# A change to a kernel

A Trainium2 kernel in Tile for eight cores. Each change is traced through the code before it is run; then its result is given, and at the end why.

## The inputs

From the reference program:

~~~python
D_MODEL = 4096
BATCH = 1
SEQ = 256
DEPTH = 1
PLE_DIM = 256
HEAD_DIM = 128
D_MIX = D_MODEL
D_GDN = D_MIX // 2
D_ATT = D_MIX - D_GDN
GDN_V_HEADS = D_GDN // HEAD_DIM
GDN_K_HEADS = GDN_V_HEADS // 2
GDN_KEY_DIM = GDN_K_HEADS * HEAD_DIM
CONV_WIDTH = 5
CONV_DIM = 2 * GDN_KEY_DIM + D_GDN
GDN_CHUNK = 64
ATT_HEADS = D_ATT // HEAD_DIM
DILATED_PATTERNS = ((128, 1), (512, 4), (2048, 16))
ROPE_THETA = 10000.0
LN_EPS = 1e-5
RMS_EPS = 1e-6
NEG_INF = -1e30
SPLITS = (GDN_KEY_DIM, GDN_KEY_DIM, D_GDN, D_GDN, 2 * GDN_V_HEADS, 2 * GDN_V_HEADS,
          D_ATT, D_ATT, D_ATT, D_ATT)
N_IN = sum(SPLITS)
SPLIT_POINTS = tuple(int(c) for c in np.cumsum(SPLITS)[:-1])
kernel_name = 'hybrid_gdn_dilated_attention_encoder_layer'
_first_inputs = setup_float32
_narrow_inputs = setup_float32
~~~

The reference program's inputs, by name, type and shape, before any split over the cores:

~~~text
x: bfloat16 [1, 256, 4096]
p: bfloat16 [1, 1, 256, 256]
w_in: bfloat16 [1, 4096, 14400]
conv_w: bfloat16 [1, 5, 4096]
a_log: bfloat16 [1, 2, 16]
dt_bias: bfloat16 [1, 2, 16]
gdn_norm_w: bfloat16 [1, 128]
w_out: bfloat16 [1, 4096, 4096]
ln1_g: bfloat16 [1, 4096]
ln1_b: bfloat16 [1, 4096]
w_ple_gate: bfloat16 [1, 4096, 4096]
w_ple_up: bfloat16 [1, 256, 4096]
ln2_g: bfloat16 [1, 4096]
ln2_b: bfloat16 [1, 4096]
~~~

## The kernel

This version passes the check below. Parts that the changes do not touch are left out, as marked.

~~~python
import numpy as np
import ml_dtypes
import concourse.bass as bass
import concourse.tile as tile
from concourse import mybir
F32 = mybir.dt.float32
BF = mybir.dt.bfloat16
ACT = mybir.ActivationFunctionType
OP = mybir.AluOpType
AX = mybir.AxisListType
NC = 8
S = 256
D = 4096
KT = 32
ALPHA = 2.0 ** 0.25
LN_EPS = 1e-5
O_Q, O_K, O_V, O_Z, O_A = 0, 1024, 2048, 4096, 6144
O_QB, O_KB, O_VB, O_ZB = 6208, 8256, 10304, 12352
def input_shard_spec():
    w8 = ("core_a", "core_b", "hbm")
    return {
        "a_log": (None, None, w8),
        "dt_bias": (None, None, w8),
        "w_out": (None, None, w8),
        "w_ple_gate": (None, None, w8),
        "w_ple_up": (None, None, w8),
    }
def _consts():
# ... lines 29 to 42 left out
    for d in range(2):
        st = (j < i) if d == 0 else (j > i)
        parts += [st & bd32, -1.0 * (st & bd64 & ~bd32), -1.0 * (st & ~bd64)]
    cb = np.concatenate([np.asarray(p, np.float32) for p in parts], axis=1).astype(bf)
# ... lines 47 to 63 left out
def kernel(tc: tile.TileContext, ins: dict, outs: list) -> None:
# ... lines 65 to 69 left out
    sel_d = nc.inline_tensor(sel_np, name="csel")
    id_d = nc.inline_tensor(id_np, name="cid")
    x, p, w_in, conv_w = ins["x"], ins["p"], ins["w_in"], ins["conv_w"]
    groups = [list(range(NC))]
    pid = nc.sync.partition_id()
    pidv = nc.vector.partition_id()
    from contextlib import ExitStack
    with ExitStack() as es:
        cp = es.enter_context(tc.sbuf_pool(name="const", bufs=1))
        wp = es.enter_context(tc.sbuf_pool(name="w", bufs=9))
        sp = es.enter_context(tc.sbuf_pool(name="work", bufs=1))
        pa = es.enter_context(tc.psum_pool(name="pa", bufs=2))
        pb = es.enter_context(tc.psum_pool(name="pb", bufs=4))
        pc = es.enter_context(tc.psum_pool(name="pc", bufs=2))
        def psa(shape, dt=F32):
            return pa.tile(shape, dt, name="acc", tag="acc")
        def psb(shape, dt=F32):
            return pb.tile(shape, dt, name="tmp", tag="tmp")
        def psc(shape, dt=F32):
            return pc.tile(shape, dt, name="att", tag="att")
        share = {"yall": ("xtok", 1), "gall": ("xtok", 1), "ofin": ("xT", 1), "tt": ("E", 1), "ah": ("Pm", 1), "t2": ("upo", 1),
                 "abw": ("E", 1), "abx": ("A1", 1), "xo": ("A0", 1), "tb": ("A1", 1), "tq": ("A2", 1), "cols0": ("P21", 2), "cols1": ("P21", 2), "rows0": ("P20", 2), "rows1": ("P20", 2), "wrm": ("wrm", 1), "gb4": ("gb4", 1), "t2b": ("ex", 2),
                 "t2t": ("pT", 1), "fin": ("zbs", 1),
                 "rstd": ("Pt0", 2), "nmr": ("Pt0", 2), "s1r2": ("Pt1", 2), "s1ga": ("Pt1", 2),
                 "mu": ("P20", 2), "var": ("P20", 2), "s2r2": ("P21", 2), "s2ga": ("P21", 2),
                 "rs": ("oT2", 1), "pTt": ("vT", 1),
                 "k2": ("k2", 1)}
        def st(shape, dt, name):
            tag, bufs = share.get(name, (name, 1))
            return sp.tile(shape, dt, name=name, tag=tag, bufs=bufs)
        ident_t = cp.tile([128, 128], BF, name="ident")
        nc.scalar.dma_start(out=ident_t[:], in_=id_d[:, :])
        ident = ident_t[:]
        one1 = cp.tile([128, 1], BF, name="one1")
        nc.vector.memset(one1[:], 1.0)
        wrm = cp.tile([128, 512], BF, name="wrm")
        nc.vector.memset(wrm[:], 0.0)
        def warm(t, n):
            for _ in range(n):
                last = nc.tensor.matmul(t[:], wrm[:, 0:128], wrm[:], start=True, stop=True)
            return last
        warm(psc([128, 512]), 7)
        xtok = st([128, 2, D], BF, "xtok")
        xv = x[0].rearrange("(b t) d -> t b d", t=128)
        def wchunk():
            return wp.tile([128, 4128], BF, name="wt", tag="wt")
        class W:
            def __init__(self, offs, width, parts=2):
                self.t = []
                for hf in range(2):
                    t = wchunk()[:, 0:4096].rearrange("p (k c) -> p k c", c=256)
                    self.t.append(t)
                self.offs, self.width, self.kk = offs, width, KT // parts
                self.parts = parts
            def load(self, i, only=None):
                k0 = i * self.kk
                t = self.t[k0 // 16]
                for n, o in enumerate(self.offs):
                    if only is not None and n != only:
                        continue
                    nc.sync.dma_start(
                        out=t[:, k0 % 16:k0 % 16 + self.kk, n * self.width:(n + 1) * self.width],
                        in_=w_in[0, k0 * 128:(k0 + self.kk) * 128, bass.ds(o, self.width)].rearrange("(k p) c -> p k c", p=128))
            def all(self):
                for i in range(self.parts):
                    self.load(i)
                return self
            def __call__(self, k, sl):
                return self.t[k // 16][:, k % 16, sl]
        w_v = W([pid * 256 + O_V], 256, parts=4)
        w_qk = W([pid * 128 + O_K, pid * 128 + O_Q], 128)
        for qd in range(4):
            nc.sync.dma_start(out=xtok[:, :, qd * 1024:(qd + 1) * 1024], in_=xv[:, :, qd * 1024:(qd + 1) * 1024])
            w_v.load(qd)
            if qd == 0:
                abw = st([128, 4, 64 + S], BF, "abw")
                wab, xs = abw[:, :, 0:64], abw[:, :, 64:64 + S]
                xo = st([128, 2, 512], BF, "xo")
                nc.sync.dma_start(out=xo[:], in_=xv[:, :, bass.ds(pid * 512, 512)])
                nc.sync.dma_start(out=wab, in_=w_in[0, bass.ds(pid * 512, 512), O_A:O_A + 64].rearrange("(k p) c -> p k c", p=128))
        cwr = st([5, 512], BF, "cwr")
# ... lines 151 to 157 left out
        cb = cp.tile([128, cb_np.shape[1]], BF, name="cb")
# ... lines 159 to 164 left out
        adt = st([128, 2, 4], BF, "adt")
        nc.gpsimd.dma_start(out=adt[:, 0, :], in_=ins["a_log"][0].rearrange("a b -> (a b)").partition_broadcast(128))
        nc.gpsimd.dma_start(out=adt[:, 1, :], in_=ins["dt_bias"][0].rearrange("a b -> (a b)").partition_broadcast(128))
        nwr = st([1, 128], BF, "nwr")
        nc.gpsimd.dma_start(out=nwr[:], in_=ins["gdn_norm_w"][:, :])
        lnr = st([64, 128], BF, "lnr")
        nc.gpsimd.dma_start(out=lnr[0:32, :], in_=ins["ln1_g"][0, :].rearrange("(k p) -> k p", p=128))
        nc.gpsimd.dma_start(out=lnr[32:64, :], in_=ins["ln1_b"][0, :].rearrange("(k p) -> k p", p=128))
        w_qb = W([pid * 256 + O_QB], 256).all()
        cf = cp.tile([128, cf_np.shape[1]], F32, name="cf")
# ... lines 175 to 177 left out
        xT = st([128, KT, S], BF, "xT")
        acc_v = [psa([128, S]) for _ in range(2)]
        for qd in range(4):
            for g in range(qd * 2, qd * 2 + 2):
                t = psb([128, 4, S], BF)
                for kk in range(4):
                    for b in range(2):
                        nc.tensor.transpose(t[:, kk, b * 128:(b + 1) * 128], xtok[:, b, (g * 4 + kk) * 128:(g * 4 + kk + 1) * 128], ident)
                if g % 2 == 0:
                    nc.vector.tensor_copy(xT[:, g * 4:(g + 1) * 4, :], t[:])
                else:
                    nc.scalar.copy(xT[:, g * 4:(g + 1) * 4, :], t[:])
            if qd == 1:
                t = psb([128, 4, S], BF)
                for kk in range(4):
                    for b in range(2):
                        nc.tensor.transpose(t[:, kk, b * 128:(b + 1) * 128], xo[:, b, kk * 128:(kk + 1) * 128], ident)
                nc.vector.tensor_copy(xs, t[:])
                abp = psb([128, 2, 64])
                for b in range(2):
                    for k in range(4):
                        nc.tensor.matmul(abp[:, b, :], xs[:, k, b * 128:(b + 1) * 128], wab[:, k, :], start=(k == 0), stop=(k == 3))
                abx = st([128, 2, NC, 16], F32, "abx")
                for b in range(2):
                    nc.vector.tensor_copy(abx[:, 0, :, b * 8:(b + 1) * 8].rearrange("p r (c h) -> p r c h", h=2), abp[:, b, :].rearrange("p (c r h) -> p r c h", r=NC, h=2))
                with tc.collective(replica_groups=groups, shared_outs=[abx[:, 1]], sems=1) as cc:
                    (recv,) = cc.sems
                    inc = cc.remote_dma_broadcast_einops(abx[:, 1], abx[:, 0], remote_sem=recv, rearrange="R p S f -> S p R f")
                    cc.wait_inc(recv, inc, acquire=[abx[:, 1]])
            for c in range(2):
                for k in range(qd * 8, qd * 8 + 8):
                    nc.tensor.matmul(acc_v[c][:], w_v(k, slice(c * 128, (c + 1) * 128)), xT[:, k, :], start=(k == 0), stop=(k == KT - 1))
        cwT = st([128, 4, 5], F32, "cwT")
        t = psb([128, 4, 8], BF)
        for n in range(4):
            nc.tensor.transpose(t[:, n, 0:5], cwr[:, n * 128:(n + 1) * 128], ident[0:5, 0:5])
        nc.vector.tensor_copy(cwT[:], t[:, :, 0:5])
        def proj_fm(wt, c):
            a = psa([128, S])
            for k in range(KT):
                nc.tensor.matmul(a[:], wt(k, slice(c * 128, (c + 1) * 128)), xT[:, k, :], start=(k == 0), stop=(k == KT - 1))
            return a
        ea = st([128, 4], F32, "ea")
# ... lines 221 to 225 left out
        def conv_silu(n, a):
            raw = sp.tile([128, S + 4], F32, name="raw", tag="raw", bufs=3)
            nc.gpsimd.memset(raw[:, 0:2], 0.0)
            nc.gpsimd.memset(raw[:, S + 2:S + 4], 0.0)
            rawc = nc.scalar.copy(raw[:, 2:S + 2], a[:])
            cv = sp.tile([128, S], F32, name="cv", tag="cv", bufs=2)
            nc.vector.tensor_scalar(cv[:], raw[:, 0:S], cwT[:, n, 0:1], None, OP.mult)
            for tp in range(1, 5):
                nc.vector.scalar_tensor_tensor(cv[:], raw[:, tp:tp + S], cwT[:, n, tp:tp + 1], cv[:], OP.mult, OP.add)
            th = sp.tile([128, S], F32, name="th", tag="th", bufs=2)
            nc.scalar.activation(th[:], cv[:], ACT.Tanh, scale=0.5)
            nc.vector.scalar_tensor_tensor(dsts[n], th[:], 1.0, cv[:], OP.add, OP.mult)
            return rawc.ins
        conv_silu(2, acc_v[0])
        conv_silu(3, acc_v[1])
        k_raw = conv_silu(1, proj_fm(w_qk, 0))
        abr = st([128, 2, 8], F32, "abr")
        nc.vector.tensor_reduce(abr[:].rearrange("p b f -> p (b f)"), abx[:, 1].rearrange("p r f -> p f r"), AX.X, OP.add)
        spi = st([128, 2, 8], F32, "spi")
        abv = abr[:].rearrange("p b (c h) -> p b c h", h=2)
        spv = spi[:].rearrange("p b (c h) -> p b c h", h=2)
        dtb = adt[:, 1, :].rearrange("p (d h) -> p d h", h=2)
        nc.vector.tensor_tensor(spv[:, :, 0:2, :], abv[:, :, 0:2, :], dtb.unsqueeze(1).to_broadcast([128, 2, 2, 2]), OP.add)
        nc.vector.tensor_scalar(spv[:, :, 2:4, :], abv[:, :, 2:4, :], -1.0, None, OP.mult)
        spe = st([128, 16], F32, "spe")
        spf = spi[:].rearrange("p b c -> p (b c)")
        with tc.issue_after(k_raw):
            nc.scalar.activation(spe[:], spf, ACT.Abs)
        nc.scalar.activation(spe[:], spe[:], ACT.Exp, scale=-1.0)
        lnin = st([128, 18], F32, "lnin")
        nc.vector.tensor_scalar(lnin[:, 0:16], spe[:], 1.0, None, OP.add)
        k2 = st([128, S], BF, "k2")
        nc.vector.tensor_tensor(k2[:], kT_[:], kT_[:], OP.mult)
        ssk = psb([128, 2])
        for b in range(2):
            nc.tensor.matmul(ssk[:, b:b + 1], k2[:, b * 128:(b + 1) * 128], one1[:], start=True, stop=True)
        nc.vector.tensor_scalar(lnin[:, 16:18], ssk[:], 4e-6, None, OP.add)
        lno = st([128, 18], F32, "lno")
# ... lines 264 to 275 left out
        def silu2(a, dst):
            zz = sp.tile([128, S], F32, name="zz", tag="raw", bufs=3)
            nc.scalar.activation(zz[:], a[:], ACT.Tanh, scale=0.5)
            nc.vector.scalar_tensor_tensor(dst, zz[:], 1.0, a[:], OP.add, OP.mult)
# ... lines 280 to 285 left out
        for blkj in range(2):
            for d in range(2):
                F = d
# ... lines 289 to 306 left out
        E = st([128, 4, 2, S], BF, "E")
        for hd in range(4):
            d = hd // 2
            gr = psb([128, S])
            F = d
# ... lines 312 to 318 left out
            ex = sp.tile([128, 2, S], F32, name="ex", tag="ex", bufs=2)
# ... lines 320 to 335 left out
        A = [st([128, 4, 2, 128], BF, f"A{n}") for n in range(3)]
        AFS = st([128, 4, 128], BF, "AFS")
        Pm = st([128, 4, 4, 128], BF, "Pm")
        for d in range(2):
            for n in range(3):
                km = sp.tile([128, 2, 128], BF, name="km", tag="km", bufs=4)
# ... lines 342 to 346 left out
            kqm = sp.tile([128, 2, 128], BF, name="kqm", tag="km", bufs=4)
            nc.gpsimd.tensor_tensor(kqm[:], kq[:, 0:4:3, :], (up if d == 0 else lo).unsqueeze(1).to_broadcast([128, 2, 128]), OP.mult)
            for h in range(2):
                hd = d * 2 + h
                F = d
# ... lines 352 to 356 left out
        def evac(o, i, e=None):
            if (cp_eng[0] if e is None else e) % 2 == 0:
                nc.vector.tensor_copy(o, i)
            else:
                nc.scalar.copy(o, i)
            cp_eng[0] += 1
        P = A[0]
        Pc, Pt, Xc = [None] * 2, [None] * 2, [None] * 2
        for b in range(2):
# ... lines 366 to 369 left out
            Pt[b] = sp.tile([128, 4, 128], BF, name="Pt", tag=f"Pt{b}", bufs=2)
            evac(Pt[b][:], t[:], b)
            Xc[b] = sp.tile([128, 4, 128], BF, name="Xc", tag=f"X{b}", bufs=2)
            for hd in range(4):
                nc.gpsimd.tensor_tensor(Xc[b][:, hd, :], ident, Pc[b][hd], OP.subtract)
        for lv in range(4):
            last = lv == 3
            for b in range(2):
# ... lines 378 to 380 left out
                Pt2 = sp.tile([128, 4, 128], BF, name="Pt", tag=f"Pt{b}", bufs=2)
                evac(Pt2[:], t1[:], b)
                if not last:
# ... lines 384 to 386 left out
                    P2 = sp.tile([128, 4, 128], BF, name="P2", tag=f"P2{b}", bufs=2)
# ... lines 388 to 390 left out
            for b in range(2):
# ... lines 392 to 394 left out
                X2 = sp.tile([128, 4, 128], BF, name="Xc", tag=f"X{b}", bufs=2)
                nc.vector.tensor_tensor(X2[:], t3[:], Xc[b][:], OP.add)
                Xc[b] = X2
        X = Xc
        def bl(hd, half):
            return half if hd < 2 else 1 - half
        def newv(nm):
            return sp.tile([128, 2, 128], BF, name=nm, tag="vv", bufs=8)
        class Stream:
            def __init__(self, d):
                self.d = d
            def mm(self, lhs, rhs, t=None, start=True, stop=True):
                if t is None:
                    t = psb([128, 2, 128])
                for h in range(2):
                    nc.tensor.matmul(t[:, h, :], lhs(self.d * 2 + h), rhs(h), start=start and h == 0, stop=stop and h == 1, skip_group_check=True)
                return t
            def ev(self, t, nm, o=None):
                if o is None:
                    o = newv(nm)
                if self.d == 0:
                    nc.vector.tensor_copy(o[:], t[:])
                else:
                    nc.scalar.copy(o[:], t[:])
                return lambda h: o[:, h, :]
        SS = [Stream(0), Stream(1)]
        dd = range(2)
        def t64(half, rhs, nm, outs=(None, None)):
            xl = lambda hd: X[bl(hd, half)][:, hd, :]
            t = [SS[d].mm(xl, rhs[d], stop=False) for d in dd]
            z = [SS[d].ev(t[d], "z") for d in dd]
            t2 = [SS[d].mm(lambda hd: A[1][:, hd, bl(hd, half), :], z[d]) for d in dd]
            r = [SS[d].ev(t2[d], "r") for d in dd]
            for d in dd:
                SS[d].mm(xl, r[d], t[d], start=False)
            return [SS[d].ev(t[d], nm, outs[d]) for d in dd]
        def minus(rhs, lhs, z, nm):
            t = [SS[d].mm(lambda hd: ident, rhs[d], stop=False) for d in dd]
            for d in dd:
                SS[d].mm(lhs, z[d], t[d], start=False)
            return [SS[d].ev(t[d], nm) for d in dd]
        def t128(half, rhs, nm):
            z = t64(half, rhs, "z64")
            dv = minus(rhs, lambda hd: A[2][:, hd, bl(hd, half), :], z, "d")
            o = st([128, 4, 128], BF, nm)
            return o, t64(half, dv, nm, [o[:, 0:2, :], o[:, 2:4, :]])
# ... lines 441 to 443 left out
        yS, _ = t128(1, rS, "yS")
        w_kb = W([pid * 256 + O_KB], 256).all()
        w_vb = W([pid * 256 + O_VB], 256).all()
        w_zb = W([pid * 256 + O_ZB], 256).all()
        def wfull(src):
            ts = []
            for n in range(4):
                t = wchunk()[:, 0:4096].rearrange("p (k c) -> p k c", c=512)
                nc.sync.dma_start(out=t, in_=src[0, n * 1024:(n + 1) * 1024, :].rearrange("(k p) c -> p k c", p=128))
                ts.append(t)
            return ts
# ... lines 455 to 465 left out
        sel = cp.tile([16, 256], F32, name="sel")
        nc.sync.dma_start(out=sel[:], in_=sel_d[:, :])
        wg = wfull(ins["w_ple_gate"])
        gb4 = st([128, 2, 512], BF, "gb4")
        for n in range(4):
            for j in range(4):
                nc.sync.dma_start(out=gb4[32 * j + n:32 * j + n + 1, :, :], in_=ins["ln2_g" if n < 2 else "ln2_b"][0:1, :].rearrange("o (a j e) -> o j a e", j=4, e=512)[:, j])
        nwT = st([128, 1], F32, "nwT")
        gT = st([128, 64], F32, "gT")
        t = psb([128, 66], BF)
        nc.tensor.transpose(t[:, 0:64], lnr[:], ident[0:64, 0:64])
        nc.vector.tensor_copy(gT[:], t[:, 0:64])
        t = psb([128, 2], BF)
        nc.tensor.transpose(t[:, 0:1], nwr[:], ident[0:1, 0:1])
        nc.vector.tensor_scalar(nwT[:], t[:, 0:1], 0.5, None, OP.mult)
        op_ = psb([128, 2, S])
        for h in range(2):
            Pv = lambda hd: Pm[:, hd, :, :].rearrange("p (b c) i -> p b (c i)", b=2)
            nc.tensor.matmul(op_[:, h, :], yF[:, h, :], Pv(h)[:, 0, :], start=True, stop=False)
            nc.tensor.matmul(op_[:, h, :], yF[:, 2 + h, :], Pv(2 + h)[:, 1, :], start=False, stop=False)
            nc.tensor.matmul(op_[:, h, 128:256], yS[:, h, :], Pv(h)[:, 1, 128:256], start=False, stop=False)
            nc.tensor.matmul(op_[:, h, 0:128], yS[:, 2 + h, :], Pv(2 + h)[:, 0, 0:128], start=False, stop=True)
        oT = st([128, 2, S], F32, "oT")
        nc.vector.tensor_copy(oT[:], op_[:])
        o2 = st([128, 2, S], BF, "o2")
        nc.scalar.activation(o2[:], oT[:], ACT.Square)
        ms = psb([128, 2, S])
        for h in range(2):
            nc.tensor.matmul(ms[:, h, :], ones, o2[:, h, :], start=True, stop=False)
            nc.tensor.matmul(ms[:, h, :], ones, q2[:], start=False, stop=True)
        rs = st([128, 2, S], F32, "rs")
        nc.vector.tensor_scalar(rs[:], ms[:], 1.0 / 128, 512e-6 * 4e-6, OP.mult, OP.add)
        nc.scalar.activation(rs[:], rs[:], ACT.Ln)
        nc.scalar.activation(rs[:], rs[:], ACT.Exp, scale=-0.5)
        on = st([128, 2, S], F32, "on")
        nc.vector.scalar_tensor_tensor(on[:], oT[:], nwT[:], rs[:], OP.mult, OP.mult)
        yall = st([128, 2, NC, 2, S], BF, "yall")
        def gather(dst, src):
            with tc.collective(replica_groups=groups, shared_outs=[dst], sems=1) as cc:
                (recv,) = cc.sems
                inc = cc.remote_dma_broadcast_einops(dst, src, remote_sem=recv, repeat="R p f -> S p R f")
                cc.wait_inc(recv, 16, acquire=[dst])
        yg = st([128, 2, S], BF, "yg")
        nc.vector.tensor_tensor(yg[:], on[:], zs[:], OP.mult)
        gather(yall[:, 0].rearrange("p r h s -> p r (h s)"), yg[:].rearrange("p h s -> p (h s)"))
        qr = st([128, 2, S], BF, "qr")
        kr = st([128, 2, S], BF, "kr")
        for (wt, dst, cs, sn) in ((w_qb, qr, cosq, sinq), (w_kb, kr, cosk, sink)):
            for h in range(2):
                a = proj_fm(wt, h)
                rb = sp.tile([128, S], BF, name="rb", tag="rb", bufs=2)
                nc.scalar.copy(rb[:], a[:])
                t = psc([128, S])
                nc.tensor.matmul(t[:], rotm, rb[:], start=True, stop=True)
                c1 = sp.tile([128, S], F32, name="c1", tag="cv", bufs=2)
                nc.vector.tensor_tensor(c1[:], a[:], cs, OP.mult)
                c2 = sp.tile([128, S], F32, name="c2", tag="th", bufs=2)
                nc.vector.tensor_tensor(c2[:], t[:], sn, OP.mult)
                nc.vector.tensor_tensor(dst[:, h, :], c1[:], c2[:], OP.add)
        vb = st([128, 2, 256], BF, "vb")
        for b in range(2):
            a = psa([128, 256])
            for k in range(KT):
                nc.tensor.matmul(a[:], xT[:, k, b * 128:(b + 1) * 128], w_vb(k, slice(0, 256)), start=(k == 0), stop=(k == KT - 1))
            nc.scalar.copy(vb[:, b, :], a[:])
        mx = st([128, 4], F32, "mx")
# ... lines 532 to 536 left out
        for h in range(2):
            for qt in range(2):
                n = h * 2 + qt
                t = psc([128, S])
                nc.tensor.matmul(t[:], qr[:, h, qt * 128:(qt + 1) * 128], kr[:, h, :], start=True, stop=True)
                lg = sp.tile([128, S], F32, name="lg", tag="lg", bufs=4)
                nc.vector.tensor_tensor_reduce(lg[:], t[:], amask[:, qt * 256:(qt + 1) * 256], 1.0, -3e38, OP.add, OP.max, mx[:, n:n + 1])
                nc.vector.tensor_scalar(nmx[:, n:n + 1], mx[:, n:n + 1], -1.0, None, OP.mult)
                e = sp.tile([128, S], BF, name="e", tag="e", bufs=4)
                nc.scalar.activation(e[:], lg[:], ACT.Exp, bias=nmx[:, n:n + 1], accum_out=den[:, n:n + 1])
                nc.vector.reciprocal(rden[:, n:n + 1], den[:, n:n + 1])
                nc.vector.tensor_scalar(e[:], e[:], rden[:, n:n + 1], 0.5, OP.mult, OP.mult)
                es_.append(e)
        for h in range(2):
            t = psc([128, 2, S], BF)
            for qt in range(2):
                for b in range(2):
                    nc.tensor.transpose(t[:, b, qt * 128:(qt + 1) * 128], es_[h * 2 + qt][:, b * 128:(b + 1) * 128], ident)
            evac(pT[:, h], t[:])
        pTt = st([128, 2, S], BF, "pTt")
        t = psb([128, 2, S], BF)
        for kk in range(2):
            for b in range(2):
# ... lines 560 to 565 left out
        for h in range(2):
            t = psc([128, S])
            for b in range(2):
                nc.tensor.matmul(t[:], vb[:, b, h * 128:(h + 1) * 128], pT[:, h, b, :], start=(b == 0), stop=(b == 1))
# ... lines 570 to 572 left out
        for c in range(4):
            t = psb([128, S])
            for kk in range(2):
                nc.tensor.matmul(t[:], wup[:, kk, c * 128:(c + 1) * 128], pTt[:, kk, :], start=(kk == 0), stop=(kk == 1))
            nc.scalar.mul(upT[:, c, :], t[:], 0.5)
        g2T = st([128, 32], BF, "g2T")
        t = psb([128, 32], BF)
        nc.tensor.transpose(t[:], g2r[:], ident[0:32, 0:32])
        nc.vector.tensor_copy(g2T[:], t[:])
# ... lines 582 to 587 left out
        nc.vector.tensor_copy(bo[:], gT[:, bass.ds(pidv * 4 + 32, 4)])
        accs = [psa([128, S]) if n < 2 else psb([128, S]) for n in range(4)]
        for hf in (0, 1):
            for c in range(4):
                for k in range(16):
                    nc.tensor.matmul(accs[c][:], wo[hf * 2 + k // 8][:, k % 8, c * 128:(c + 1) * 128], yall[:, hf, k // 2, k % 2, :], start=(hf == 0 and k == 0), stop=(hf == 1 and k == 15))
        tt = st([128, 4, S], F32, "tt")
        tb = st([128, 4, S], BF, "tb")
        tq = st([128, 4, S], BF, "tq")
        uall = []
        for hp in range(2):
            ub = sp.tile([128, 2, 258], BF, name="ub", tag="ub", bufs=2)
            for c2 in range(2):
                c = hp * 2 + c2
                nc.vector.scalar_tensor_tensor(tt[:, c, :], xT[:, bass.ds(pidv * 4 + c, 1), :].rearrange("p a s -> p (a s)"), ALPHA, accs[c][:], OP.mult, OP.add)
                nc.scalar.mul(ub[:, c2, 2:258], tt[:, c, :], go[:, c:c + 1])
                nc.gpsimd.tensor_copy(ub[:, c2, 0:1], go[:, c:c + 1])
                nc.gpsimd.tensor_copy(ub[:, c2, 1:2], bo[:, c:c + 1])
            ua = wchunk()[:].rearrange("p (r f) -> p r f", r=NC)
            uall.append(ua.rearrange("p r (h s) -> p r h s", h=2))
            if hp == 0:
                gather(ua, ub[:].rearrange("p h s -> p (h s)"))
        oh = st([128, 3], BF, "oh")
        nc.gpsimd.memset(oh[:], 0.0)
        nc.gpsimd.memset(oh[:, 1:2], 1.0)
        r = psb([2, S])
        for c in range(4):
            nc.vector.tensor_copy(tb[:, c, :], tt[:, c, :])
            nc.scalar.activation(tq[:, c, :], tt[:, c, :], ACT.Square)
            for n, src in enumerate((tb, tq)):
                nc.tensor.matmul(r[:], oh[:, 1 - n:3 - n], src[:, c, :], start=(n == 0 and c == 0), stop=(n == 1 and c == 3))
        rows2 = st([2, S], F32, "s1r2")
        nc.vector.tensor_copy(rows2[:], r[:])
        ga = st([16, S], F32, "s1ga")
        with tc.collective(replica_groups=groups, shared_outs=[ua, ga[:]], sems=2) as cc:
            rc0, rc1 = cc.sems
            cc.remote_dma_broadcast_einops(ua, ub[:].rearrange("p h s -> p (h s)"), remote_sem=rc0, repeat="R p f -> S p R f")
            cc.remote_dma_broadcast_einops(ga[:], rows2[:], remote_sem=rc1, repeat="R p f -> S (R p) f")
            cc.wait_inc(rc0, 16, acquire=[ua])
            cc.wait_inc(rc1, 16, acquire=[ga[:]])
        ga_ = st([128, 4], F32, "ga_")
        ba_ = st([128, 4], F32, "ba_")
        nc.vector.tensor_scalar(ga_[:], go[:], ALPHA, None, OP.mult)
        nc.vector.tensor_scalar(ba_[:], bo[:], ALPHA, None, OP.mult)
        for c in range(4):
            nc.scalar.mul(tt[:, c, :], tt[:, c, :], ga_[:, c:c + 1])
        ohd = st([128, 3], BF, "ohd")
        nc.gpsimd.memset(ohd[:], 1.0 / D)
        nc.gpsimd.memset(ohd[:, 0:1], -1.0 / D)
        gacc = [psc([128, 258]) if n < 2 else psa([128, 258]) for n in range(4)]
        def gate_mm(hp, c, sl=slice(0, 258)):
            for r in range(NC):
                for h in range(2):
                    k = r * 4 + hp * 2 + h
                    mm = nc.tensor.matmul(gacc[c][:, sl], wg[k // 8][:, k % 8, c * 128:(c + 1) * 128], uall[hp][:, r, h, sl], start=(hp == 0 and r == 0 and h == 0), stop=(hp == 1 and r == 7 and h == 1), skip_group_check=True)
            return mm
        gate_mm(0, 0)
        gate_mm(0, 1)
        stp = psb([128, 2, S])
        for n in range(2):
            sel_mm = nc.tensor.matmul(stp[:, n, :], sel[:, n * 128:128 + n * 128], ga[:], start=True, stop=True)
        mu = st([128, S], F32, "mu")
        nc.vector.tensor_copy(mu[:], stp[:, 0, :])
        var = st([128, S], F32, "var")
        nc.vector.tensor_tensor(var[:], mu[:], mu[:], OP.mult)
        nc.vector.tensor_tensor(var[:], stp[:, 1, :], var[:], OP.subtract)
        nc.vector.tensor_scalar(var[:], var[:], 0.0, LN_EPS, OP.max, OP.add)
        rstd = st([128, S], F32, "rstd")
        nc.scalar.activation(rstd[:], var[:], ACT.Ln)
        nc.scalar.activation(rstd[:], rstd[:], ACT.Exp, scale=-0.5)
        nmr = st([128, S], F32, "nmr")
        nc.vector.scalar_tensor_tensor(nmr[:], mu[:], -1.0, rstd[:], OP.mult, OP.mult)
        ah = st([128, 4, S], F32, "ah")
        ah_ops = {}
        for c in range(4):
            ml = sp.tile([128, S], F32, name="ml", tag="cv", bufs=2)
            nc.scalar.activation(ml[:], nmr[:], ACT.Identity, scale=ga_[:, c:c + 1], bias=ba_[:, c:c + 1])
            nc.vector.tensor_tensor(ah[:, c, :], tt[:, c, :], rstd[:], OP.mult)
            (nc.vector if c == 0 else nc.gpsimd).tensor_tensor(ah[:, c, :], ah[:, c, :], ml[:], OP.add)
        HALF = [slice(0, 128), slice(128, 256)]
        ITEMS = [(0, slice(0, 256)), (1, slice(0, 256)), (2, slice(0, 256)), (3, HALF[0]), (3, HALF[1])]
        t2bt = st([128, 4, S], BF, "t2b")
        t2b = [t2bt[:, c, sl] for c, sl in ITEMS]
        last = {}
        def q(fn, *a, **kw):
            eng = fn.__self__
            with ExitStack() as o:
                if eng in last:
                    o.enter_context(tc.issue_after(last[eng]))
                r = fn(*a, **kw)
            last[eng] = r.ins
            return r
        V, A, T = nc.vector, nc.scalar, nc.tensor
        with tc.issue_after(sel_mm.ins):
            gate_mm(0, 2)
            gate_mm(0, 3)
            for c in range(3):
                gate_mm(1, c)
            gate_mm(1, 3, slice(0, 130))
            last[T] = gate_mm(1, 3, slice(130, 258)).ins
        gallt = st([128, 4, NC * S], BF, "gall")
        gall = [gallt[:, n].rearrange("p (r s) -> p r s", r=NC) for n in range(3)]
        gall += [gallt[:, 3, n * 1024:(n + 1) * 1024].rearrange("p (r s) -> p r s", r=NC) for n in range(2)]
        st2t = psb([128, 2, 4])
        st2 = [st2t[:, b, 0:3] for b in range(2)]
        dmy = psb([128, 512])
        def dummies(n):
            for _ in range(n):
                q(T.matmul, dmy[:], wrm[:, 0:128], wrm[:], start=True, stop=True)
        dummies(3)
        sall = [st([128, NC, 3], F32, f"sall{b}") for b in range(2)]
        sloc = [st([128, 3], F32, f"sloc{b}") for b in range(2)]
        cols = [st([128, 128], BF, f"cols{b}") for b in range(2)]
        for b in range(2):
            nc.gpsimd.memset(cols[b][:], 0.0)
        cgb, hb, gps, tqs = {}, {}, {}, {}
        def p1a(n):
            c, sl = ITEMS[n]
            if n < 4:
                cgb[c] = sp.tile([128, 2], F32, name="cgb", tag="cgb", bufs=2)
                q(V.tensor_copy, cgb[c][:], gacc[c][:, 0:2])
                hb[c] = sp.tile([128, 1], F32, name="hb", tag="hb", bufs=2)
                nc.gpsimd.tensor_scalar(hb[c][:], cgb[c][:, 1:2], 0.5, None, OP.mult)
            gps[n] = sp.tile([128, S], F32, name="gp", tag="lg", bufs=4)[:, 0:sl.stop - sl.start]
            q(V.tensor_tensor, gps[n], gacc[c][:, 2 + sl.start:2 + sl.stop], rstd[:, sl], OP.mult)
        def p1b(n):
            c, sl = ITEMS[n]
            q(V.scalar_tensor_tensor, gps[n], nmr[:, sl], cgb[c][:, 0:1], gps[n], OP.mult, OP.add)
            q(A.activation, gps[n], gps[n], ACT.Tanh, bias=hb[c][:], scale=0.5)
        def p2(n):
            c, sl = ITEMS[n]
            q(V.scalar_tensor_tensor, gps[n], gps[n], 1.0, upT[:, c, sl], OP.add, OP.mult)
            q(V.tensor_tensor, t2b[n], gps[n], ah[:, c, sl], OP.add)
            tqs[n] = sp.tile([128, S], BF, name="t2q", tag="e", bufs=4)[:, 0:sl.stop - sl.start]
        def sq(n):
            q(A.activation, tqs[n], t2b[n], ACT.Square)
        def stats(n):
            c, sl = ITEMS[n]
            for b in range(2):
                if HALF[b].start < sl.start or HALF[b].stop > sl.stop:
                    continue
                ts_ = slice(HALF[b].start - sl.start, HALF[b].stop - sl.start)
                for src, m in ((t2b[n], slice(0, 2)), (tqs[n], slice(2, 3))):
                    q(T.matmul, st2[b][:, m], src[:, ts_], ohd[:, m], start=c == 0 and b == 0 and m.start == 0, stop=c == 3 and b == 1 and m.start == 2, skip_group_check=True)
        p1a(0)
        p1b(0)
        for n in range(3):
            p1a(n + 1)
            p2(n)
            p1b(n + 1)
            sq(n)
        p1a(4)
        p1b(4)
        p2(3)
        sq(3)
        p2(4)
        sq(4)
        ofin = st([128, 2, D], BF, "ofin")
        NPRE = 6
        aps = {}
        def pre(n, cs=range(4)):
            b, r = divmod(n, NC)
            if n not in aps:
                aps[n] = (psa, psc, psa, psc, psb, psb, psa, psc, psa, psc, psb, psb, psb, psa, psc, psa)[n]([128, 4, 128])
            for c in cs:
                lhsT = gall[c][:, r, HALF[b]] if c < 3 else gall[3 + b][:, r, :]
                q(T.matmul, aps[n][:, c, :], lhsT, dg[:, r * 4 + c, :], start=c == 0, stop=False, skip_group_check=True)
        ss = [st([128, 3], F32, f"ss{b}") for b in range(2)]
        v2 = [st([128, 1], F32, f"v2{b}") for b in range(2)]
        sd = [st([128, 1], F32, f"sd{b}") for b in range(2)]
        r2 = [st([128, 1], F32, f"rr2{b}") for b in range(2)]
        rows = [st([128, 128], BF, f"rows{b}") for b in range(2)]
        def chain_a(b):
            q(V.tensor_reduce, ss[b][:], sall[b][:].rearrange("p r k -> p k r"), AX.X, OP.add)
            cv = cols[b][:].rearrange("p (j k) -> p k j", k=32)
            nmu, mu2, msq = ss[b][:, 0:1], ss[b][:, 1:2], ss[b][:, 2:3]
            q(V.scalar_tensor_tensor, v2[b][:], nmu, mu2, msq, OP.mult, OP.add)
            q(V.tensor_copy, cv[:, 0, :], nmu.to_broadcast([128, 4]))
            q(V.tensor_scalar, v2[b][:], v2[b][:], 0.0, LN_EPS, OP.max, OP.add)
            q(V.tensor_tensor, cv[:, 1, :], nmu.to_broadcast([128, 4]), cv[:, 0, :], OP.subtract)
        def chain_b(b):
            q(A.activation, sd[b][:], v2[b][:], ACT.Sqrt)
            cv = cols[b][:].rearrange("p (j k) -> p k j", k=32)
            q(A.activation, cv[:, 2, :], v2[b][:].to_broadcast([128, 4]), ACT.Sqrt)
        def chain_c(b):
            cv = cols[b][:].rearrange("p (j k) -> p k j", k=32)
            q(V.tensor_tensor, cv[:, 3, :], sd[b][:].to_broadcast([128, 4]), cv[:, 2, :], OP.subtract)
            q(V.reciprocal, r2[b][:], sd[b][:])
        def chain_d(b):
            q(T.transpose, tT[:, b, :], cols[b][:], ident)
        def chain_e(b):
            q(V.tensor_copy, rows[b][:], tT[:, b, :])
        def k4(n):
            b, r = divmod(n, NC)
            j = 32 * (r % 4)
            q(T.matmul, aps[n][:], rows[b][j:j + 4, :], gb4[j:j + 4, r // 4, :], start=False, stop=True, skip_group_check=True)
        def fin(n):
            b, r = divmod(n, NC)
            sl = slice(r * 512, (r + 1) * 512)
            av = aps[n][:].rearrange("p c e -> p (c e)")
            if r % 2 == 0 or n == 3:
                q(A.activation, ofin[:, b, sl], av, ACT.Copy, scale=r2[b][:])
            else:
                q(V.tensor_scalar, ofin[:, b, sl], av, r2[b][:], None, OP.mult)
            if n > 1:
                sl = slice((r - 1) * 512, (r + 1) * 512)
            if n in (0, 1, 3, 4, 7, 9, 11, 13, 15):
                if n == 4:
                    sl = slice(r * 512, (r + 2) * 512)
                nc.sync.dma_start(out=out[0, b * 128:(b + 1) * 128, sl], in_=ofin[:, b, sl])
        early = (1, 3, 5, 4, 0, 2)
        pieces = [(gall[0], t2b[0]), (gall[1], t2b[1]), (gall[2], t2b[2]), (gall[3], t2b[3]), (sall[0][:], sloc[0][:]), (gall[4], t2b[4]), (sall[1][:], sloc[1][:])]
        with tc.collective(replica_groups=groups, shared_outs=[dst for dst, _ in pieces], sems=len(pieces)) as cc:
            def bc(n):
                cc.remote_dma_broadcast_einops(*pieces[n], remote_sem=cc.sems[n], repeat="R p f -> S p R f")
            def arrive(n):
                cc.wait_inc(cc.sems[n], 16, acquire=[pieces[n][0]])
            for n in range(4):
                bc(n)
            for n in range(4):
                arrive(n)
            for n in early:
                pre(n, [0])
            stats(0)
            stats(1)
            for n in early:
                pre(n, [1])
            stats(2)
            dummies(1)
            stats(3)
            q(V.tensor_copy, sloc[0][:], st2[0])
            bc(4)
            bc(5)
            dummies(1)
            stats(4)
            q(V.tensor_copy, sloc[1][:], st2[1])
            bc(6)
            for n in range(4, 7):
                arrive(n)
        for n in early:
            pre(n, [2])
        for n in range(NPRE):
            pre(n, [3])
        dummies(2)
        tT = psb([128, 2, 128], BF)
        chain_a(0)
        chain_b(0)
        chain_c(0)
        chain_d(0)
        dummies(1)
        chain_a(1)
        chain_b(1)
        chain_e(0)
        chain_c(1)
        for n in range(6):
            k4(n)
        chain_d(1)
        dummies(3)
        fin(0)
        fin(1)
        pre(6)
        pre(7)
        chain_e(1)
        fin(2)
        fin(3)
        pre(8)
        pre(9)
        fin(5)
        fin(4)
        for g in (6, 10, 14):
            for n in range(g, min(g + 4, 16)):
                k4(n)
            for n in range(g + 4, min(g + 8, 16)):
                fin(n - 4)
                pre(n)
            if g == 10:
                fin(12)
# ... lines 865 to 869 left out
~~~

## The check

Each version is built for the chip and then run in the instruction-level simulator with its race detector on. The run must end, and the outputs must be finite and agree with the reference within bounds. A version can fail by a data race, a semaphore race, a deadlock, NaN or inf, wrong values, a read of memory that it has not written, or a refusal by the build. The simulator fills memory that was never written with NaN and refuses most reads of bytes that still belong to an earlier tile. Tile gives a tile its slot at its first write; tiles of one tag take their slots in the order in which the code first writes them, while other ready work may be reordered; a deadlock over slots is found when the kernel is built. The race detector takes semaphore waits and drains, with what follows from them, as order. Queue order serves between TensorE's matmuls and transposes, except in the row-tile case below; on another engine it does not order a compute instruction's write after an earlier compute instruction's read, whatever the distance. It also counts as data races, when nothing orders them, two engines on one PSUM bank and 32-partition quadrant, reads included; two matmuls from different row tiles of one tiling mode into one bank and quadrant; and two Pool instructions in which different Q7 cores both read or both write the same 16 partitions, the cores being counted from each operand's start partition. A wait on an engine's compute instruction covers its earlier compute instructions. Most reads of SBUF or PSUM bytes last written under another tensor's name are refused, padding included.

## Change 1, to the kernel above

~~~diff
--- before.py
+++ after.py
@@ -88,7 +88,7 @@
         def psc(shape, dt=F32):
             return pc.tile(shape, dt, name="att", tag="att")
         share = {"yall": ("xtok", 1), "gall": ("xtok", 1), "ofin": ("xT", 1), "tt": ("E", 1), "ah": ("Pm", 1), "t2": ("upo", 1),
-                 "abw": ("E", 1), "abx": ("A1", 1), "xo": ("A0", 1), "tb": ("A1", 1), "tq": ("A2", 1), "cols0": ("P21", 2), "cols1": ("P21", 2), "rows0": ("P20", 2), "rows1": ("P20", 2), "wrm": ("wrm", 1), "gb4": ("gb4", 1), "t2b": ("ex", 2),
+                 "abw": ("E", 1), "abx": ("A1", 1), "xo": ("A0", 1), "tb": ("A1", 1), "tq": ("A2", 1), "cols0": ("P21", 2), "cols1": ("P21", 2), "rows0": ("P20", 2), "rows1": ("P20", 2), "wrm": ("wrm", 1), "gb4": ("on", 1), "t2b": ("ex", 2),
                  "t2t": ("pT", 1), "fin": ("zbs", 1),
                  "rstd": ("Pt0", 2), "nmr": ("Pt0", 2), "s1r2": ("Pt1", 2), "s1ga": ("Pt1", 2),
                  "mu": ("P20", 2), "var": ("P20", 2), "s2r2": ("P21", 2), "s2ga": ("P21", 2),
@@ -634,12 +634,17 @@
         ohd = st([128, 3], BF, "ohd")
         nc.gpsimd.memset(ohd[:], 1.0 / D)
         nc.gpsimd.memset(ohd[:, 0:1], -1.0 / D)
-        gacc = [psc([128, 258]) if n < 2 else psa([128, 258]) for n in range(4)]
-        def gate_mm(hp, c, sl=slice(0, 258)):
+        HALF = [slice(0, 128), slice(128, 256)]
+        FULL = slice(0, 256)
+        ITEMS = [(0, FULL), (1, FULL), (2, HALF[0]), (3, HALF[0]), (2, HALF[1]), (3, HALF[1])]
+        gsl = [slice(2 + sl.start if sl.start else 0, 2 + sl.stop) for _, sl in ITEMS]
+        gacc = [(psc, psc, psa, psa, psb, psb)[n]([128, g.stop - g.start]) for n, g in enumerate(gsl)]
+        def gate_mm(hp, n):
+            c = ITEMS[n][0]
             for r in range(NC):
                 for h in range(2):
                     k = r * 4 + hp * 2 + h
-                    mm = nc.tensor.matmul(gacc[c][:, sl], wg[k // 8][:, k % 8, c * 128:(c + 1) * 128], uall[hp][:, r, h, sl], start=(hp == 0 and r == 0 and h == 0), stop=(hp == 1 and r == 7 and h == 1), skip_group_check=True)
+                    mm = nc.tensor.matmul(gacc[n][:], wg[k // 8][:, k % 8, c * 128:(c + 1) * 128], uall[hp][:, r, h, gsl[n]], start=(hp == 0 and r == 0 and h == 0), stop=(hp == 1 and r == 7 and h == 1), skip_group_check=True)
             return mm
         gate_mm(0, 0)
         gate_mm(0, 1)
@@ -664,8 +669,6 @@
             nc.scalar.activation(ml[:], nmr[:], ACT.Identity, scale=ga_[:, c:c + 1], bias=ba_[:, c:c + 1])
             nc.vector.tensor_tensor(ah[:, c, :], tt[:, c, :], rstd[:], OP.mult)
             (nc.vector if c == 0 else nc.gpsimd).tensor_tensor(ah[:, c, :], ah[:, c, :], ml[:], OP.add)
-        HALF = [slice(0, 128), slice(128, 256)]
-        ITEMS = [(0, slice(0, 256)), (1, slice(0, 256)), (2, slice(0, 256)), (3, HALF[0]), (3, HALF[1])]
         t2bt = st([128, 4, S], BF, "t2b")
         t2b = [t2bt[:, c, sl] for c, sl in ITEMS]
         last = {}
@@ -679,22 +682,19 @@
             return r
         V, A, T = nc.vector, nc.scalar, nc.tensor
         with tc.issue_after(sel_mm.ins):
-            gate_mm(0, 2)
-            gate_mm(0, 3)
-            for c in range(3):
-                gate_mm(1, c)
-            gate_mm(1, 3, slice(0, 130))
-            last[T] = gate_mm(1, 3, slice(130, 258)).ins
+            for n in range(2, 6):
+                gate_mm(0, n)
+            for n in range(6):
+                last[T] = gate_mm(1, n).ins
         gallt = st([128, 4, NC * S], BF, "gall")
-        gall = [gallt[:, n].rearrange("p (r s) -> p r s", r=NC) for n in range(3)]
-        gall += [gallt[:, 3, n * 1024:(n + 1) * 1024].rearrange("p (r s) -> p r s", r=NC) for n in range(2)]
+        gall = [gallt[:, n].rearrange("p (r s) -> p r s", r=NC) for n in range(2)]
+        gall += [gallt[:, c, b * 1024:(b + 1) * 1024].rearrange("p (r s) -> p r s", r=NC) for b in range(2) for c in (2, 3)]
         st2t = psb([128, 2, 4])
         st2 = [st2t[:, b, 0:3] for b in range(2)]
         dmy = psb([128, 512])
         def dummies(n):
             for _ in range(n):
                 q(T.matmul, dmy[:], wrm[:, 0:128], wrm[:], start=True, stop=True)
-        dummies(3)
         sall = [st([128, NC, 3], F32, f"sall{b}") for b in range(2)]
         sloc = [st([128, 3], F32, f"sloc{b}") for b in range(2)]
         cols = [st([128, 128], BF, f"cols{b}") for b in range(2)]
@@ -703,13 +703,13 @@
         cgb, hb, gps, tqs = {}, {}, {}, {}
         def p1a(n):
             c, sl = ITEMS[n]
-            if n < 4:
-                cgb[c] = sp.tile([128, 2], F32, name="cgb", tag="cgb", bufs=2)
-                q(V.tensor_copy, cgb[c][:], gacc[c][:, 0:2])
-                hb[c] = sp.tile([128, 1], F32, name="hb", tag="hb", bufs=2)
+            if sl.start == 0:
+                cgb[c] = sp.tile([128, 2], F32, name="cgb", tag="cgb", bufs=4)
+                q(V.tensor_copy, cgb[c][:], gacc[n][:, 0:2])
+                hb[c] = sp.tile([128, 1], F32, name="hb", tag="hb", bufs=4)
                 nc.gpsimd.tensor_scalar(hb[c][:], cgb[c][:, 1:2], 0.5, None, OP.mult)
             gps[n] = sp.tile([128, S], F32, name="gp", tag="lg", bufs=4)[:, 0:sl.stop - sl.start]
-            q(V.tensor_tensor, gps[n], gacc[c][:, 2 + sl.start:2 + sl.stop], rstd[:, sl], OP.mult)
+            q(V.tensor_tensor, gps[n], gacc[n][:, 0 if sl.start else 2:gsl[n].stop - gsl[n].start], rstd[:, sl], OP.mult)
         def p1b(n):
             c, sl = ITEMS[n]
             q(V.scalar_tensor_tensor, gps[n], nmr[:, sl], cgb[c][:, 0:1], gps[n], OP.mult, OP.add)
@@ -728,20 +728,10 @@
                     continue
                 ts_ = slice(HALF[b].start - sl.start, HALF[b].stop - sl.start)
                 for src, m in ((t2b[n], slice(0, 2)), (tqs[n], slice(2, 3))):
-                    q(T.matmul, st2[b][:, m], src[:, ts_], ohd[:, m], start=c == 0 and b == 0 and m.start == 0, stop=c == 3 and b == 1 and m.start == 2, skip_group_check=True)
-        p1a(0)
-        p1b(0)
-        for n in range(3):
-            p1a(n + 1)
-            p2(n)
-            p1b(n + 1)
-            sq(n)
-        p1a(4)
-        p1b(4)
-        p2(3)
-        sq(3)
-        p2(4)
-        sq(4)
+                    q(T.matmul, st2[b][:, m], src[:, ts_], ohd[:, m], start=n == 0 and b == 0 and m.start == 0, stop=n == 5 and m.start == 2, skip_group_check=True)
+        for f, n in ((p1a, 0), (p1b, 0), (p2, 0), (sq, 0), (p1a, 1), (p1b, 1), (p1a, 2), (p1b, 2), (p2, 1), (sq, 1), (p1a, 3), (p1b, 3),
+                     (p2, 2), (p1a, 4), (sq, 2), (p1b, 4), (p2, 3), (sq, 3), (p1a, 5), (p1b, 5), (p2, 4), (sq, 4), (p2, 5), (sq, 5)):
+            f(n)
         ofin = st([128, 2, D], BF, "ofin")
         NPRE = 6
         aps = {}
@@ -750,7 +740,7 @@
             if n not in aps:
                 aps[n] = (psa, psc, psa, psc, psb, psb, psa, psc, psa, psc, psb, psb, psb, psa, psc, psa)[n]([128, 4, 128])
             for c in cs:
-                lhsT = gall[c][:, r, HALF[b]] if c < 3 else gall[3 + b][:, r, :]
+                lhsT = gall[c][:, r, HALF[b]] if c < 2 else gall[c + 2 * b][:, r, :]
                 q(T.matmul, aps[n][:, c, :], lhsT, dg[:, r * 4 + c, :], start=c == 0, stop=False, skip_group_check=True)
         ss = [st([128, 3], F32, f"ss{b}") for b in range(2)]
         v2 = [st([128, 1], F32, f"v2{b}") for b in range(2)]
@@ -796,7 +786,7 @@
                     sl = slice(r * 512, (r + 2) * 512)
                 nc.sync.dma_start(out=out[0, b * 128:(b + 1) * 128, sl], in_=ofin[:, b, sl])
         early = (1, 3, 5, 4, 0, 2)
-        pieces = [(gall[0], t2b[0]), (gall[1], t2b[1]), (gall[2], t2b[2]), (gall[3], t2b[3]), (sall[0][:], sloc[0][:]), (gall[4], t2b[4]), (sall[1][:], sloc[1][:])]
+        pieces = [(gall[n], t2b[n]) for n in range(6)] + [(sall[b][:], sloc[b][:]) for b in range(2)]
         with tc.collective(replica_groups=groups, shared_outs=[dst for dst, _ in pieces], sems=len(pieces)) as cc:
             def bc(n):
                 cc.remote_dma_broadcast_einops(*pieces[n], remote_sem=cc.sems[n], repeat="R p f -> S p R f")
@@ -806,23 +796,21 @@
                 bc(n)
             for n in range(4):
                 arrive(n)
+            dummies(1)
+            for n in range(4):
+                stats(n)
+            q(V.tensor_copy, sloc[0][:], st2[0])
             for n in early:
-                pre(n, [0])
-            stats(0)
-            stats(1)
-            for n in early:
-                pre(n, [1])
-            stats(2)
-            dummies(1)
-            stats(3)
-            q(V.tensor_copy, sloc[0][:], st2[0])
+                pre(n, [0, 1])
+            bc(6)
             bc(4)
             bc(5)
+            stats(4)
             dummies(1)
-            stats(4)
+            stats(5)
             q(V.tensor_copy, sloc[1][:], st2[1])
-            bc(6)
-            for n in range(4, 7):
+            bc(7)
+            for n in range(4, 8):
                 arrive(n)
         for n in early:
             pre(n, [2])
~~~

### Trace

1. The hunks, in the diff's order.
 - `share`: `gb4` moves from tag `("gb4", 1)` to `("on", 1)`.
 - `ITEMS` and `HALF` move up. Six items now exist: channels 0 and 1 full, channels 2 and 3 as halves. `gsl` is added, and `gacc` becomes six PSUM tiles (psc, psc, psa, psa, psb, psb). `gate_mm` takes an item index.
 - The old `HALF`/`ITEMS` lines are removed.
 - The `issue_after(sel_mm.ins)` block runs items 2 to 5 for hp 0, then 0 to 5 for hp 1. `gall` is cut into six views, and `dummies(3)` is dropped.
 - `p1a`: `cgb` and `hb` get 4 buffers, filled when `sl.start == 0`.
 - `stats` start and stop flags change, and the phase order is written out as a list.
 - `pre`: new `lhsT` index.
 - `pieces`: 8 entries, so 8 semaphores. The collective body is reordered.

2. The gate slices, by numbers. `gsl` is 0:258 twice, 0:130 twice, 130:258 twice, so the `gacc` widths are 258, 258, 130, 130, 128, 128. Each is at most 1032 bytes in fp32, inside one bank. `p1a(0)` reads 2:258 (256 columns), `p1a(2)` reads 2:130 (128 columns), and `p1a(4)` reads 0:128, against `rstd[:, sl]` of the same widths. `cgb[2]` is written by item 2 and read again by item 4's `p1b`, and `cgb[3]` by items 3 and 5. Four buffers keep all four live. The shapes agree.

3. Does any gate accumulation lose its sum? Each item has its own tile, and hence its own bank. Its first matmul (hp 0, r 0, h 0) starts and its last (hp 1, r 7, h 1) stops. Previously both halves of channel 3 shared a bank; now no two groups do. This matches the Trainium skill's PSUM page, where a start clears the written-bits of the bank's quadrants.

4. PSUM tag `tmp` has four slots. The late first writes run `accs[2]`, `accs[3]`, `r`, `stp`, `gacc[4]`, `gacc[5]`, `dmy`, `st2t`, `aps[5]`, `aps[4]`, `tT`, and after it `aps[10]`, `aps[11]`, `aps[12]`. `gacc[4]` and `gacc[5]` can take the slots of `accs`, whose readers are the `tt` operations. `dmy` and `st2t` follow `r` and `stp`, whose readers are done before `rstd`. `aps[5]` and `aps[4]` need `gacc[4]` and `gacc[5]` freed by `p1a(4)` and `p1a(5)`, which do not depend on `pre`. `tT` needs `st2t`, freed by the `sloc[1]` copy before it. `acc` and `att` similarly go from `gacc[0..3]` to `aps`. No cycle arises here.

5. The statistics. `stats(0)` with b=0, m=0:2 starts and clears the bank; the later columns find clear bits and overwrite, then add. Items 0 to 3 give half 0 all four channels before `sloc[0]` is copied. Items 4 and 5 complete half 1 before `sloc[1]`. For the `t2q` tag `e` (4 buffers), `sq(4)` waits for `stats(0)` and `sq(5)` for `stats(1)`. Those need only items 0 and 1, and the TensorE chain ahead of them needs nothing from `sq(4)`. That closes.

6. `gall` indices: `pre` reads `gall[c + 2 * b]` for c = 2, 3. That gives 2, 3 for b=0 and 4, 5 for b=1, matching the list order (b outer, c inner) and `ITEMS` 2 to 5. `pieces[6]` and `pieces[7]` are the two `sall`/`sloc` pairs. `bc(0..3)`, 6, 4, 5, 7 are all issued, and `arrive(0..7)` are all waited, each on its own semaphore for 16. `bc(6)` follows the copy of `sloc[0]`, `bc(7)` that of `sloc[1]`. Early `pre` calls touch only channels 0 and 1, and each accumulator starts at c=0.

7. Now the tag of `gb4`. Size: `st([128, 2, 512], BF, "gb4")` is 2 × 512 × 2 = 2048 bytes per partition. `on = st([128, 2, S], F32, "on")` is 2 × 256 × 4 = 2048 bytes. `on` has no entry in `share`, so `share.get(name, (name, 1))` gives tag `on` with one buffer. The two tiles now share a single slot, and the sizes fit.

8. Which is written first? The line `nc.sync.dma_start(out=gb4[32 * j + n:...` comes right after `wg = wfull(...)`, before `nwT`, `op_` and `rs`. The write of `on` comes later: `nc.vector.scalar_tensor_tensor(on[:], oT[:], nwT[:], rs[:], OP.mult, OP.mult)`. Tiles of one tag are first written in code order, so `gb4` takes the slot and `on` must wait for `gb4` to be released.

9. When is `gb4` released? Its only printed readers are in `k4`: `rows[b][j:j + 4, :], gb4[j:j + 4, r // 4, :]`. `k4` runs for n = 0 to 5 after `chain_c(0)`, then for 6 to 9, 10 to 13, and last 14 and 15. Release therefore follows n = 15, because each release depends on all accessors.

10. Does `k4` depend on `on`? Question: could `k4` run with no value from `on`? `on` feeds `nc.vector.tensor_tensor(yg[:], on[:], zs[:], OP.mult)`, and `yg` is sent by `gather(yall[:, 0]...)`. The `accs` matmuls read `yall[:, hf, ...]` with hf = 0, and `tt` is made from `accs`. From `tt` come `ub`, `rows2`, `ga`, `stp`, `rstd`, then `gps`, `t2b`, `sloc`, `sall`, `ss`, `cols`, `tT`, and `rows[b]`, which `k4` takes as its stationary operand. `aps[n]`, which `k4` accumulates into, also comes from `gall` and so from `t2b`. The answer is no.

11. The cycle: the `on` write waits for the release of `gb4`; that release waits for `k4(15)`; `k4(15)` waits through step 10's chain for the `on` write. Reordering cannot break it, since a write of `on` before `gb4` would go against the tag's write order. Before the change `gb4` had a tag to itself, so there was no such wait. Left-out lines can add readers of `gb4`, but cannot take away those in `k4`.

12. Ranking. The slot cycle is certain on every schedule and is found while the kernel is built, before any run. Steps 2 to 6 turned up no competing fault. The forecast is a deadlock over the single `on` slot, reported by the build.

Verdict before the run: it deadlocks (chance of passing: 3 in 100).

### Result

The version deadlocked.

~~~text
concourse.bass_interp.DeadlockException: Deadlock detected!
Tile on_1119 (needed by I-1120, InstTensorScalarPtr from kernel.py::501) is waiting for a slot of tag 'on' (without tag= or offset=, a tile's tag is its name) of pool 'work' (bufs=1); all of that tag's slots are held by gb4_1072.
If the tiles on a line above must be live at the same time, raise bufs= for their tag or give some of them another tag.
Core 0, ins I-1123, InstTensorTensor from kernel.py::509 deadlocked waiting for instruction I-1120, InstTensorScalarPtr from kernel.py::501 to complete in instruction I-1123
Core 0, ins I-1126, InstRemoteDMABroadcastHostgenTriggerAnt from kernel.py::506 deadlocked waiting for instruction I-1123, InstTensorTensor from kernel.py::509 to complete in instruction I-1126
Core 0, ins I-1127, InstRemoteWaitInc from kernel.py::507 deadlocked waiting for instruction I-1126, InstRemoteDMABroadcastHostgenTriggerAnt from kernel.py::506 to complete in instruction I-1127
Core 0, ins I-1509, InstRemoteDMABroadcastHostgenTriggerAnt from kernel.py::504 deadlocked waiting for instruction I-1127, InstRemoteWaitInc from kernel.py::507 to start in instruction I-1509
Core 0, ins I-1510, InstRegisterAlu from kernel.py::504 deadlocked waiting for instruction I-1126, InstRemoteDMABroadcastHostgenTriggerAnt from kernel.py::506 to start in instruction I-1510
Core 0, ins I-1511, InstRemoteDMABroadcastHostgenTriggerAnt from kernel.py::506 deadlocked waiting for instruction I-1509, InstRemoteDMABroadcastHostgenTriggerAnt from kernel.py::504 to complete in instruction I-1511
Core 0, ins I-1511, InstRemoteDMABroadcastHostgenTriggerAnt from kernel.py::506 deadlocked waiting for instruction I-1510, InstRegisterAlu from kernel.py::504 to start in instruction I-1511
Core 0, ins I-1512, InstRemoteWaitInc from kernel.py::507 deadlocked waiting for instruction I-1511, InstRemoteDMABroadcastHostgenTriggerAnt from kernel.py::506 to complete in instruction I-1512
[cut]
~~~

## Trying a fix

Steps 7 to 11 found this fault: `on_1119`, needed by I-1120 at line 501, waits while `gb4_1072` holds tag `on`. A repair must write `on` before `gb4`; moving the loads below the first `gather` does so and keeps the shared slot.

~~~diff
--- before.py
+++ after.py
@@ -467,8 +467,4 @@
         nc.sync.dma_start(out=sel[:], in_=sel_d[:, :])
         wg = wfull(ins["w_ple_gate"])
-        gb4 = st([128, 2, 512], BF, "gb4")
-        for n in range(4):
-            for j in range(4):
-                nc.sync.dma_start(out=gb4[32 * j + n:32 * j + n + 1, :, :], in_=ins["ln2_g" if n < 2 else "ln2_b"][0:1, :].rearrange("o (a j e) -> o j a e", j=4, e=512)[:, j])
         nwT = st([128, 1], F32, "nwT")
         gT = st([128, 64], F32, "gT")
@@ -509,4 +505,8 @@
         nc.vector.tensor_tensor(yg[:], on[:], zs[:], OP.mult)
         gather(yall[:, 0].rearrange("p r h s -> p r (h s)"), yg[:].rearrange("p h s -> p (h s)"))
+        gb4 = st([128, 2, 512], BF, "gb4")
+        for n in range(4):
+            for j in range(4):
+                nc.sync.dma_start(out=gb4[32 * j + n:32 * j + n + 1, :, :], in_=ins["ln2_g" if n < 2 else "ln2_b"][0:1, :].rearrange("o (a j e) -> o j a e", j=4, e=512)[:, j])
         qr = st([128, 2, S], BF, "qr")
         kr = st([128, 2, S], BF, "kr")
~~~

The slot passes from `on` to `gb4` once the `yg` product has read `on`, and that product needs nothing from `gb4`. Both tiles take 2048 bytes, so no space is added, and every `gb4` row that `k4` reads is still loaded. The remaining risks are a left-out use of either tile and a fault in the new gate or collective order that the build deadlock hid; the trace shows neither. Chance of passing: 88 in 100.

The patched version passed the check.

The pass confirms the repair: `gb4` can follow `on` in the shared slot, and the patched version, not run on a chip, ends with outputs within bounds. The patch cures the fault and keeps the whole change. It gives up the chance to load `gb4` before the `yg` product has read `on`. Writing `on` before `gb4` is a must only while the two share one slot: a second buffer for the tag, or another tag for `gb4`, as the message proposes, would also remove the wait, if the space in SBUF allows it, but would give up the single shared slot. The six-item split and the new collective order passed with it but were not tested alone.

## Why change 1 failed

Tiles of one tag share its slots in the order of their first writes, and a slot passes on only when all accessors of its holder are done. The first half comes from the check's text, the second from step 9. Before the change `gb4` had a tag to itself, so its early load held nothing that `on` needed.

On a chip. The build stops while the instructions are being ordered, so no program exists and nothing reaches a chip.

The trace in hindsight. The forecast was right, by the real cause. Steps 8 to 11 decided it.

Recounted, both tiles are 2048 bytes per partition, the six `gacc` widths are 258, 258, 130, 130, 128 and 128, and `gall[c + 2 * b]` gives 2, 3, 4 and 5 as stated.

Step 11 allows that left-out lines might read `gb4` too; that could not loosen the cycle. The build stopped before any program existed, so the first failure settled little in steps 2 to 6. The patched version keeps the six-item gate split, `cgb` and `hb` with four buffers, the `stats` flags, the eight `pieces` and the shared slot, and its pass agrees with those steps in the simulator.

To carry over. When a tile is moved onto another tile's one-buffer tag, find which is written first and check that none of its reads and writes depends on the second, directly or through other instructions; equal sizes, as here, do not settle that.
